# A change to a kernel

A Trainium2 kernel in raw Bass. Each change is traced through the code before it is run; then its result is given, and at the end why.

## The inputs

From the reference program:

~~~python
D_MODEL = 1024
BATCH = 1
SEQ = 512
DEPTH = 1
CHUNK = 64
Q_BLOCK = 128
GLA_HEADS = 4
GLA_DK = 128
GLA_DV = 256
GLA_RANK = 16
GLA_TAU = 16.0
GLA_QK = GLA_HEADS * GLA_DK
GLA_V = GLA_HEADS * GLA_DV
FOX_HEADS = 8
FOX_HD = 128
FOX_W = FOX_HEADS * FOX_HD
N_EXPERTS = 32
TOP_K = 4
D_FF = 1024
SWIGLU_LIMIT = 7.0
SWIGLU_ALPHA = 1.702
MOE_BLOCK = 128
LN_EPS = 1e-5
DEEPNORM_ALPHA = (2 * DEPTH) ** 0.25
DEEPNORM_BETA = (8 * DEPTH) ** -0.25
IN_SPLITS = (GLA_QK, GLA_QK, GLA_V, GLA_RANK, GLA_V, FOX_W, FOX_W, FOX_W, FOX_HEADS, D_MODEL, D_MODEL)
IN_COLS = sum(IN_SPLITS)
kernel_name = "gla_fox_gated_hybrid_moe_deepnorm"
_drawn_inputs = setup_inputs
def setup_inputs(seed: int = 0) -> dict:
    key = jax.random.key(seed)
    ks = jax.random.split(key, 24)
    L, D, E = DEPTH, D_MODEL, N_EXPERTS
    nrm = lambda k, shape: jax.random.normal(k, shape, jnp.float32)
    col_scale = np.ones((IN_COLS,), np.float32)
    off = 2 * GLA_QK
    col_scale[off:off + GLA_V] = DEEPNORM_BETA
    off = 2 * GLA_QK + GLA_V + GLA_RANK + GLA_V + 2 * FOX_W
    col_scale[off:off + FOX_W] = DEEPNORM_BETA
    w_in = nrm(ks[1], (L, D, IN_COLS)) * (D ** -0.5) * jnp.asarray(col_scale)
    return {
        "x": nrm(ks[0], (BATCH, SEQ, D)),
        "ln_in_g": 1.0 + 0.02 * nrm(ks[2], (D,)),
        "ln_in_b": 0.02 * nrm(ks[3], (D,)),
        "w_in": w_in,
        "w_gla_gate_up": nrm(ks[4], (L, GLA_RANK, GLA_QK)) * (GLA_RANK ** -0.5),
        "b_gla_gate": 1.0 + 0.5 * nrm(ks[5], (L, GLA_QK)),
        "g_gla_norm": 1.0 + 0.02 * nrm(ks[6], (L, GLA_DV)),
        "b_forget": 4.0 + 0.5 * nrm(ks[7], (L, FOX_HEADS)),
        "w_gla_proj": nrm(ks[8], (L, GLA_V, D)) * (GLA_V ** -0.5) * DEEPNORM_BETA,
        "w_fox_proj": nrm(ks[9], (L, FOX_W, D)) * (FOX_W ** -0.5) * DEEPNORM_BETA,
        "w_out": nrm(ks[10], (L, D, D)) * (D ** -0.5) * DEEPNORM_BETA,
        "ln_mix_g": 1.0 + 0.02 * nrm(ks[11], (L, D)),
        "ln_mix_b": 0.02 * nrm(ks[12], (L, D)),
        "w_router": nrm(ks[13], (L, D, E)) * (D ** -0.5),
        "b_router": 0.01 * nrm(ks[14], (L, E)),
        "w_gate_up": nrm(ks[15], (L, E, D, 2 * D_FF)) * (D ** -0.5) * DEEPNORM_BETA,
        "b_gate_up": 0.02 * nrm(ks[16], (L, E, 2 * D_FF)),
        "w_down": nrm(ks[17], (L, E, D_FF, D)) * (D_FF ** -0.5) * DEEPNORM_BETA,
        "b_down": 0.02 * nrm(ks[18], (L, E, D)),
        "ln_ffn_g": 1.0 + 0.02 * nrm(ks[19], (L, D)),
        "ln_ffn_b": 0.02 * nrm(ks[20], (L, D)),
    }
def setup_inputs(seed=0):
    import zlib
    import numpy as np
    out = dict(_drawn_inputs(seed))
    spreads = {}
    factors = {'w_gla_gate_up': 4.491,
     'g_gla_norm': 29.232,
     'b_forget': 57.112,
     'b_router': 6.92,
     'b_gate_up': 8.0,
     'b_down': 6.319,
     'ln_ffn_g': 8.042,
     'ln_ffn_b': 8.362,
     'w_fox_proj': 3.687}
    for name, (base, spread) in spreads.items():
        noise = np.random.default_rng([zlib.crc32(name.encode()), seed]).standard_normal(out[name].shape)
        drawn = base * np.exp(spread * noise) if base else spread * noise
        out[name] = __import__('jax').numpy.asarray(drawn.astype(out[name].dtype))
    for name, factor in factors.items():
        out[name] = (out[name] * factor).astype(out[name].dtype)
    return out
~~~

## The kernel

This version passes the check below. Parts that the changes do not touch are left out, as marked.

~~~python
import numpy as np
import concourse.bass as bass
from concourse import mybir
ALU = mybir.AluOpType
ACT = mybir.ActivationFunctionType
F32 = mybir.dt.float32
F32R = mybir.dt.float32r
BF16 = mybir.dt.bfloat16
I32 = mybir.dt.int32
U32 = mybir.dt.uint32
AX_X = mybir.AxisListType.X
P = 128
D = 1024
T = 512
TT = T // P
KT = D // P
# ... lines 17 to 22 left out
E = 32
TOPK = 4
FF = 1024
LIMIT, SLOPE = 7.0, 1.702
EPS = 1e-5
ALPHA = 2.0 ** 0.25
BIG = 4096.0
OVMAX = 16
# ... lines 31 to 42 left out
XRAW, XSPL = 6, 4
# ... lines 44 to 64 left out
GUC, DNC = KT, 4
STEPC = GUC + DNC
# ... lines 67 to 71 left out
class Steps:
    def __init__(self, engine, sem, start):
        self.engine, self.sem, self.start, self.used = engine, sem, start, 0
    def link(self, instruction):
        self.used += 1
        instruction.then_inc(self.sem, 1)
        self.engine.wait_ge(self.sem, self.start + self.used)
    def mark(self, instruction):
        self.used += 1
        instruction.then_inc(self.sem, 1)
    def join(self):
        self.engine.wait_ge(self.sem, self.start + self.used)
def build(nc, a, out):
    base = -(-nc.sbuf_base // 128) * 128
    def at(name, kb, shape, dtype=F32):
        return nc.alloc_sbuf_tensor_at(name, shape, dtype, offset=base + int(kb * 1024))
# ... lines 88 to 124 left out
    bias_hi = at("bias_hi", 179, [P, 768], F32R)
    bias_lo = at("bias_lo", 182, [P, 768], F32R)
    h2 = at("h2", 80, [P, TT, D])
# ... lines 128 to 150 stand in the diff
    raw2 = at("raw2", 128, [P, XRAW - RAW, CE])
    whi2 = at("whi2", 96, [P, CE], F32R)
    wlo2 = at("wlo2", 112, [P, CE], F32R)
    slots = at("slots", 124, [P, TT, P], F32R)
    xg = at("xg", 144, [P, D])
    xT_hi = at("xT_hi", 148, [P, KT, P], F32R)
    xT_lo = at("xT_lo", 152, [P, KT, P], F32R)
# ... lines 158 to 160 left out
    aT_hi = at("aT_hi", 168, [P, KT, P], F32R)
# ... lines 162 to 164 left out
    aT_lo = at("aT_lo", 184, [P, KT, P], F32R)
    acc = at("acc", 80, [P, TT, D])
    ident = at("ident", 192, [P, P])
    suffix = at("suffix", 192.5, [P, P])
    incl = at("incl", 193, [P, P])
    strict = at("strict", 193.5, [P, P])
    ones = at("ones", 194, [P, P])
# ... lines 172 to 174 left out
    iota = at("iota", 195.5, [P, T])
    w_rt = at("w_rt", 197.5, [P, KT, E])
# ... lines 177 to 180 left out
    b_rt = at("b_rt", 201.25, [P, E])
# ... lines 182 to 193 left out
    stats = vec(TT, 12)
    mv = vec(TT, 2)
    rstd = vec(TT)
# ... lines 197 to 204 left out
    tokcode = vec(TT)
# ... lines 206 to 209 left out
    queue = vec(4, 2)
    ovexp = vec(1)
    eps_c = vec(1)
    warm = vec(1)
    ovbase = vec(1)
    gidx = at("gidx", 202.75, [P, 1], U32)
    didx = at("didx", 202.875, [P, 1], U32)
    psA = nc.alloc_psum_tensor("psA", [P, 4, 512], F32)
    psX = nc.alloc_psum_tensor("psX", [P, 4, 512], F32)
# ... lines 219 to 221 left out
    acc_dram = nc.dram_tensor("acc_dram", [T + P, D], F32, kind="Internal").ap()
# ... lines 223 to 226 left out
    S = nc.alloc_semaphore
    const_ready = S("const_ready")
# ... lines 229 to 249 left out
    f_done, f_evac, fneg_zero, fneg_hi, fneg_lo = (
        S("f_done"), S("f_evac"), S("fneg_zero"), S("fneg_hi"), S("fneg_lo"))
    at_score, at_max, at_exp, at_prob, at_turn, at_probT, at_out, at_evac = (
# ... lines 253 to 259 stand in the diff
    slot_ready, tab_done, tab_ready = S("slot_ready"), S("tab_done"), S("tab_ready")
    xg_in, xt_done, xT_hi_s, xT_lo_s = S("xg_in"), S("xt_done"), S("xT_hi_s"), S("xT_lo_s")
    tile_used = S("tile_used")
# ... lines 263 to 266 left out
    wo_done, wo_evac = S("wo_done"), S("wo_evac")
    gu_done, up_ev = S("gu_done"), S("up_ev")
    gate_min, silu_done, act_ready = S("gate_min"), S("silu_done"), S("act_ready")
    aturn_done, aT_hi_s, aT_lo_s = S("aturn_done"), S("aT_hi_s"), S("aT_lo_s")
# ... lines 271 to 274 left out
    acc_out, last_in, last_ready, last_out = S("acc_out"), S("last_in"), S("last_ready"), S("last_out")
    fin_ready, fin_out, over_done = S("fin_ready"), S("fin_out"), S("over_done")
    dve_seq, act_seq, fin_seq = S("dve_seq"), S("act_seq"), S("fin_seq")
    var_ready, std_ready, gsqrt_done = S("var_ready"), S("std_ready"), S("gsqrt_done")
# ... lines 279 to 282 left out
    acc_tiles = acc_dram.rearrange("(t p) d -> t p d", p=P)
# ... lines 284 to 320 left out
    def _(sp):
# ... lines 322 to 340 left out
        for c, (kind, j, source, col) in enumerate(DENSE):
            if c >= RAW:
                o = c - RAW
                sp.wait_ge(hi_ready, o + 1)
                sp.wait_ge(lo_ready, o + 1)
            src = sources[source].rearrange("(k p) c -> p k c", p=P)[:, :, col:col + CW]
            sp.dma_start(raw[:, c % RAW, :].rearrange("p (k c) -> p k c", k=KT), src).then_inc(raw_in[c % RAW], 16)
# ... lines 348 to 352 left out
        def load_gu(e, c, slot):
            sp.dma_start(xraw(slot), w_gu[e, c * P:(c + 1) * P, :]).then_inc(raw_in[slot], 16)
        def load_dn(e, q, slot):
            src = w_dn[e, 2 * q * P:2 * (q + 1) * P, :].rearrange("(k p) c -> p k c", p=P)
            sp.dma_start(xraw(slot).rearrange("p (k c) -> p k c", k=2), src).then_inc(raw_in[slot], 16)
        def after(n):
# ... lines 359 to 365 stand in the diff
                after(c - XRAW)
            load_gu(0, c, c % XRAW)
        def body(i):
            for c in range(STEPC):
                after(tile_no(i, c) - XRAW)
                if c < GUC:
# ... lines 372 to 379 left out
        def finish(n):
            for t in range(TT):
                sp.dma_start(acc[:, t, :], acc_tiles[t]).then_inc(acc_in[t], 16)
            for t in range(TT):
                sp.wait_ge(fin_ready, TT * n + t + 1)
                sp.dma_start(out_tiles[t], acc[:, t, :]).then_inc(fin_out, 16)
            sp.wait_ge(fin_out, 16 * TT * (n + 1))
# ... lines 387 to 403 left out
    def _(pool):
# ... lines 405 to 421 left out
        marks.mark(g.iota(tokcode, [[P, TT]], base=-int(BIG), channel_multiplier=1,
                          allow_small_or_imprecise_dtypes=True))
        marks.mark(g.iota(spare, [[0, 1]], base=T, channel_multiplier=1, allow_small_or_imprecise_dtypes=True))
# ... lines 425 to 444 left out
        build.const_total = marks.used
# ... lines 446 to 455 left out
        for t in range(TT):
            g.dma_start(h2[:, t, :], h_tiles[t]).then_inc(h_back, 16)
        g.dma_start(lnmix_g[:], bcast(a["ln_mix_g"][0])).then_inc(lnmix_in, 16)
        g.dma_start(lnmix_b[:], bcast(a["ln_mix_b"][0])).then_inc(lnmix_in, 16)
        pool.wait_ge(h2_norm, 1)
# ... lines 461 to 473 stand in the diff
            if turned is not None:
                pool.wait_ge(xt_done, turned)
            pool.sem_inc(gathers, 1)
            g.indirect_dma_start(xg[:], None, h2_dram, bass.IndirectOffsetOnAxis(ap=gidx[:, 0:1], axis=0),
                                 bounds_check=token_bound, oob_is_err=False).then_inc(xg_in, 16)
        def scatter(i):
            pool.wait_ge(y_ready, i + 1)
            if isinstance(i, int) and i == 0:
                pool.wait_ge(acc_out, 16 * (TT + 1))
# ... lines 483 to 485 left out
            g.indirect_dma_start(acc_dram, bass.IndirectOffsetOnAxis(ap=didx[:, 0:1], axis=0), y_t[:], None,
                                 bounds_check=row_bound, oob_is_err=True, compute_op=ALU.add).then_inc(y_out, 16)
        def load_bgu(e):
            for part in range(2):
                g.dma_start(bgu[part:P:32, :], bgu_rows[part, e, :].rearrange("(n c) -> n c", c=512)).then_inc(bgu_in, 16)
# ... lines 491 to 506 stand in the diff
                load_bgu(i + 1)
                gather(i + 3, i + 2)
# ... lines 509 to 511 left out
        with pool.Fori(2, E - 1) as i:
            body(i, False)
        body(E - 1, True)
        pool.wait_ge(tab_ready, E + 3)
        pool.wait_ge(y_out, 16 * (E - 1))
        pool.wait_ge(xt_done, E)
# ... lines 518 to 536 left out
    def _(act):
        s_ = nc.scalar
        seq = Steps(act, act_seq, 0)
# ... lines 540 to 546 left out
        def h_hi(t):
            act.wait_ge(h_turned, t + 1)
            ps = psX[:, 2 * (t % 2):2 * (t % 2) + 2, :].rearrange("p b (k c) -> p (b k) c", k=4)
            s_.copy(hT_hi[:, :, t * P:(t + 1) * P], ps).then_inc(hT_hi_s, 1)
        def std(n):
            act.wait_ge(var_ready, n + 1)
            t = n % TT
            s_.activation(rstd[:, t:t + 1], mv[:, t, 1:2], ACT.Sqrt, bias=eps_c).then_inc(std_ready, 1)
# ... lines 555 to 610 left out
        def hook(s):
# ... lines 612 to 653 left out
            if 0 <= q < ATT_SLOTS:
                for b, (h, t) in enumerate(attention_tiles(q)):
                    act.wait_ge(at_max, 2 * q + b + 1)
                    row = probs[:, b, 0:P * (t + 1)]
# ... lines 658 to 677 left out
        for u in range(4):
            pair = slice(2 * u, 2 * u + 2)
            s_.copy(hT_hi[:, pair, :], foxT[:, pair, :]).then_inc(fox_hi, 1)
        for c in range(NPROJ + 2, NCD):
            dense_hi(c)
        def mix_high(i):
            act.wait_ge(dve_half, 2 * (NCD - NPROJ) - KT + i + 1)
            s_.copy(mix_hi[:, i, :], mix[:, i, :]).then_inc(mix_hi_s, 1)
        for i in range(4):
            mix_high(i)
        for j in range(4):
            raw_wait(act, NCD + j)
            act.wait_ge(half_done, 2 * (NCD - SPL + j // 2 + 1))
            s_.copy(wo_high(j), raw[:, (NCD + j) % RAW, :]).then_inc(wo_hi_s, 1)
# ... lines 692 to 695 left out
        mix_high(7)
        def tile_hi(slot, uses, n, c):
# ... lines 698 to 721 stand in the diff
            s_.copy(dst[:], ps).then_inc(sem, 1)
        def silu(i):
            act.wait_ge(gate_min, i + 1)
            s_.activation(act_t[:], gate_t[:], ACT.Silu, scale=SLOPE).then_inc(silu_done, 1)
        def y_evac(i, free):
            act.wait_ge(dn_done, i + 1)
# ... lines 728 to 742 stand in the diff
            silu(i)
            for c in range(XSPL):
                step_hi(i + 1, c)
            y_evac(i - 1, i + 3)
            turned_hi(aturn_done, i + 1, aT_hi, aT_hi_s)
        for t in range(TT):
            final_std(2 * TT + t, t)
        act.wait_ge(var_ready, 3 * TT + 1)
        s_.activation(lstd, lmean[:, 1:2], ACT.Sqrt, bias=eps_f).then_inc(std_ready, 1)
        y_evac(E - 1, E + 3)
        act.wait_ge(routed, 1)
# ... lines 754 to 767 left out
    def _(dve):
        v = nc.vector
        seq = Steps(dve, dve_seq, 0)
        def norm_stats(t, row, chain):
            chain.mark(v.bn_stats(stats[:, t, 0:6], row[:, 0:512]))
            chain.link(v.bn_stats(stats[:, t, 6:12], row[:, 512:1024]))
            v.bn_aggr(mv[:, t, :], stats[:, t, :]).then_inc(var_ready, 1)
        def norm_apply(n, t, row, gain, offset, chain):
            dve.wait_ge(std_ready, n + 1)
            chain.link(v.reciprocal(rstd[:, t:t + 1], rstd[:, t:t + 1]))
            chain.link(v.scalar_tensor_tensor(row, row, mv[:, t, 0:1], gain, ALU.subtract, ALU.mult))
            return v.scalar_tensor_tensor(row, row, rstd[:, t:t + 1], offset, ALU.mult, ALU.add)
# ... lines 780 to 783 left out
        def h_lo(t):
            dve.wait_ge(hT_hi_s, t + 1)
            ps = psX[:, 2 * (t % 2):2 * (t % 2) + 2, :].rearrange("p b (k c) -> p (b k) c", k=4)
            cols = slice(t * P, (t + 1) * P)
# ... lines 788 to 903 left out
        for c in range(NPROJ, NCD):
# ... lines 905 to 907 left out
            else:
                for jj in (2 * (c + 2 - NCD), 2 * (c + 2 - NCD) + 1):
                    dve.wait_ge(wo_hi_s, jj + 1)
                    slot = (NCD + jj) % RAW
                    v.tensor_tensor(raw_lo[:, slot, :], raw[:, slot, :], wo_high(jj).bitcast(F32),
                                    ALU.subtract).then_inc(wo_lo_s, 1)
            for half in range(2):
                i = 2 * j + half
                bank = 2 * (c % 2) + half
                dve.wait_ge(half_done, 2 * c + half + 1)
                if kind == "gp":
                    ins = v.tensor_tensor(mix[:, i, :], mix[:, i, :], psA[:, bank, :], ALU.mult)
                else:
                    seq.link(v.tensor_tensor(szf[:, i, :], szf[:, i, :], psA[:, bank, :], ALU.mult))
                    ins = v.tensor_tensor(mix[:, i, :], mix[:, i, :], szf[:, i, :], ALU.add)
                ins.then_inc(dve_half, 1)
                if kind == "fp" and i >= 1:
                    mix_low(i - 1)
# ... lines 926 to 989 stand in the diff
            ins.then_inc(slot_ready, 1)
        def shift_queue(chain):
            chain.join()
            chain.link(v.tensor_copy(queue[:, 0, :], queue[:, 1, :]))
            chain.link(v.tensor_copy(queue[:, 1, :], queue[:, 2, :]))
# ... lines 995 to 1017 stand in the diff
            v.tensor_tensor(lo[:], ps, hi[:].bitcast(F32), ALU.subtract).then_inc(sem, 1)
        def swiglu_in(i):
            dve.wait_ge(gu_done, i + 1)
            v.tensor_scalar(gate_t[:], psA[:, 0:2, :].rearrange("p b c -> p (b c)"), LIMIT, None,
                            ALU.min).then_inc(gate_min, 1)
            v.tensor_scalar(up_t[:], psA[:, 2:4, :].rearrange("p b c -> p (b c)"), LIMIT, -LIMIT, ALU.min,
                            ALU.max).then_inc(up_ev, 1)
        def swiglu_out(i):
            dve.wait_ge(silu_done, i + 1)
# ... lines 1027 to 1058 stand in the diff
            turned_lo(xT_hi_s, i + 2, xT_hi, xT_lo, xT_lo_s)
            step_lo(i + 1, 0)
            swiglu_out(i)
            for c in range(1, XSPL):
                step_lo(i + 1, c)
            turned_lo(aT_hi_s, i + 1, aT_hi, aT_lo, aT_lo_s)
# ... lines 1065 to 1071 left out
        seq.used = start + body_used * (E - 1)
        dve.wait_ge(y_out, 16 * (E - 1))
        shift_queue(seq)
        v.tensor_scalar(didx[:], queue[:, 0, 0:1], BIG, spare, ALU.add, ALU.min).then_inc(tab_ready, 1)
# ... lines 1076 to 1087 left out
        row = up_t[:]
# ... lines 1089 to 1098 left out
        with dve.If(count > 0):
            with dve.Fori(0, count) as j:
                chain = Steps(dve, dve_seq, start + (DVE_OV_LINKS + 1) * j)
                e = dve.value_load(ovtab[0:1, bass.ds(j, 1)], min_val=0, max_val=E - 1)
                first = dve.value_load(ovtab[0:1, bass.ds(j + OVMAX, 1)], min_val=P, max_val=3 * P)
# ... lines 1104 to 1124 left out
    def _(pe):
        mm = nc.tensor.matmul
# ... lines 1127 to 1131 left out
        def turn(dst, src, done):
            for k in range(KT):
                ins = nc.tensor.transpose(dst[:, k // 4, (k % 4) * P:(k % 4 + 1) * P], src[:, k * P:(k + 1) * P],
                                          ident[:])
            ins.then_inc(done, 1)
        pe.wait_ge(ones_ready, 1)
        pe.wait_ge(lnin_in, 32)
        for b in range(4):
            row = slice(32 * b, 32 * b + 1)
# ... lines 1141 to 1197 left out
        def hook(s):
# ... lines 1199 to 1256 left out
            if s == FSLOT:
                pe.wait_ge(lsf_ready, 1)
                pe.wait_ge(gla_out, GH)
                for t in range(TT):
                    for u in range(t + 1):
                        tri = incl if u == t else ones
                        mm(psX[:, 0, t * FH:(t + 1) * FH], tri[:], lsf[:, u, :], start=u == 0, stop=u == t)
                for r in range(2):
                    for t in range(TT):
                        for u in range(t + 1):
                            tri = incl if u == t else ones
# ... lines 1268 to 1312 left out
        for s in range(4):
            hook(s)
        for c in range(2, NCD):
# ... lines 1316 to 1331 stand in the diff
                dst = psA[:, 2 * (t % 2) + j // 2, (j % 2) * CW:(j % 2 + 1) * CW]
                for k in range(KT):
                    if t == 0 and j == 0:
                        pe.wait_ge(mix_lo_s, k + 1)
# ... lines 1336 to 1376 stand in the diff
        def gate_up(n, c):
            tile_ready(n)
            hi, lo = xsplit(c)
            for b in range(4):
                cols = slice(b * 512, (b + 1) * 512)
                ins = passes(psA[:, b, :], (xT_hi[:, c, :], xT_lo[:, c, :]), (hi[:, cols], lo[:, cols]), c == 0, False)
            ins.then_inc(tile_used, 1)
        def gate_up_bias(i):
# ... lines 1385 to 1388 left out
            ins.then_inc(gu_done, 1)
        def down(n, c, q):
            tile_ready(n)
            hi, lo = xsplit(c)
            for kk in range(2):
                k = 2 * q + kk
                for b in range(2):
                    cols = slice(kk * D + b * 512, kk * D + (b + 1) * 512)
# ... lines 1397 to 1399 left out
        def down_bias(i):
            pe.wait_ge(bdn_in, 32 * (i + 1))
            for b in range(2):
                rows = slice(32 * b, 32 * b + 2)
# ... lines 1404 to 1410 stand in the diff
            pe.wait_ge(xT_lo_s, x + 1)
            turn(psT, act_t, aturn_done)
# ... lines 1413 to 1445 stand in the diff
            turn_a(i, i + 1)
        body(1)
        with pe.Fori(2, E) as i:
            body(i)
        split_ready(aT_hi_s, aT_lo_s, E)
# ... lines 1451 to 1488 left out
~~~

## The check

Each version is built for the chip and then run in the instruction-level simulator with its race detector on. The run must end, and the outputs must be finite and agree with the reference within bounds. A version can fail by a data race, a semaphore race, a deadlock, NaN or inf, wrong values, a read of memory that it has not written, or a refusal by the build. The simulator fills memory that was never written with NaN and refuses most reads of bytes that still belong to an earlier tile. The race detector takes semaphore waits and drains, with what follows from them, as order. Queue order serves between TensorE's matmuls and transposes, except in the row-tile case below; on another engine it does not order a compute instruction's write after an earlier compute instruction's read, whatever the distance. It also counts as data races, when nothing orders them, two engines on one PSUM bank and 32-partition quadrant, reads included; two matmuls from different row tiles of one tiling mode into one bank and quadrant; and two Pool instructions in which different Q7 cores both read or both write the same 16 partitions, the cores being counted from each operand's start partition. A wait on an engine's compute instruction covers its earlier compute instructions. Most reads of SBUF or PSUM bytes last written under another tensor's name are refused, padding included.

## Change 1, to the kernel above

~~~diff
--- before.py
+++ after.py
@@ -128,23 +128,24 @@
     lnmix_g = at("lnmix_g", 160, [P, D])
     lnmix_b = at("lnmix_b", 164, [P, D])
     h2T = at("h2T", 128, [P, KT, T])
-    posm = at("posm", 104, [P, TT, E + 2])
-    vals = at("vals", 105, [P, TT, E + 2, 4], F32R)
-    gval = at("gval", 126, [P, TT, E])
-    logits = at("logits", 112, [P, TT, E])
-    top_v = at("top_v", 113, [P, TT, 8])
-    top_i = at("top_i", 113.25, [P, TT, 8], U32)
-    top_f = at("top_f", 113.5, [P, TT, 8])
-    gate_e = at("gate_e", 113.75, [P, TT, TOPK])
-    gate_s = at("gate_s", 114, [P, TT])
-    gate_r = at("gate_r", 114.25, [P, TT])
-    gates = at("gates", 114.5, [P, TT, TOPK])
-    hot = at("hot", 115, [P, 3, TT, E, TOPK])
-    member3 = at("member3", 121, [P, TT, 3 * E])
-    posb = at("posb", 122.5, [P, TT, E])
-    ovflag = at("ovflag", 123, [3 * E, 1])
-    ovpre = at("ovpre", 123.25, [3 * E, 1])
-    ovhot = at("ovhot", 123.5, [3 * E, OVMAX])
+    posm = at("posm", 188, [P, TT, E + 2])
+    vals = at("vals", 189, [P, TT, E + 2, 4], F32R)
+    gval = at("gval", 168, [P, TT, E])
+    posb = at("posb", 169, [P, TT, E])
+    member3 = at("member3", 169.5, [P, TT, 3 * E])
+    ovflag = at("ovflag", 171, [3 * E, 1])
+    ovpre = at("ovpre", 171.125, [3 * E, 1])
+    ovhot = at("ovhot", 171.25, [3 * E, OVMAX])
+    top_v = at("top_v", 171.5, [P, TT, 8])
+    top_i = at("top_i", 171.625, [P, TT, 8], U32)
+    top_f = at("top_f", 171.75, [P, TT, 8])
+    hot = at("hot", 176, [P, E, TOPK])
+    weight = at("weight", 176.5, [P, TT, E])
+    logitsT = at("logitsT", 179, [E, P])
+    logits = at("logits", 179.5, [P, TT, E])
+    gate_s = at("gate_s", 187, [P, TT])
+    gate_r = at("gate_r", 187.125, [P, TT])
+    blank = at("blank", 187.25, [1, P])
     ovtab = at("ovtab", 108, [1, 2 * OVMAX + 1], I32)
     lnffn_g = at("lnffn_g", 120, [P, D])
     lnffn_b = at("lnffn_b", 172, [P, D])
@@ -253,7 +254,10 @@
         S("at_score"), S("at_max"), S("at_exp"), S("at_prob"), S("at_turn"), S("at_probT"),
         S("at_out"), S("at_evac"))
     h2_norm, h2_turned, h2T_evac, h2_out = S("h2_norm"), S("h2_turned"), S("h2T_evac"), S("h2_out")
-    lg_done, ge_in, ge_exp = S("lg_done"), S("ge_in"), S("ge_exp")
+    lg_done, lg_out, lg_turned = S("lg_done"), S("lg_out"), S("lg_turned")
+    ge_in, ge_exp = S("ge_in"), S("ge_exp")
+    blank_ready = S("blank_ready")
+    counts_in, placed, vals_ready, counts_done = S("counts_in"), S("placed"), S("vals_ready"), S("counts_done")
     mem_ready, pos_done, flag_ready, pre_done, ovhot_ready, ovlist_done, routed = (
         S("mem_ready"), S("pos_done"), S("flag_ready"), S("pre_done"), S("ovhot_ready"),
         S("ovlist_done"), S("routed"))
@@ -359,7 +363,7 @@
             sp.wait_ge(lo_ready, NCD + n + 1)
         for c in range(GUC):
             if c < RAW:
-                sp.wait_ge(wo_done, TT)
+                sp.wait_ge(wo_done, 2 * TT)
             elif c < XRAW:
                 sp.wait_ge(lg_done, TT)
             else:
@@ -461,13 +465,10 @@
         pool.wait_ge(bias_out, 64)
         g.memset(xg[:], 0.0).then_inc(const_ready, 1)
         for t in range(TT):
-            pool.wait_ge(h2_norm, t + 1)
+            pool.wait_ge(h2_norm, 2 * (t + 1))
             g.dma_start(h2_tiles[t], h2[:, t, :]).then_inc(h2_out, 16)
         pool.wait_ge(h2_out, 16 * TT)
         pool.wait_ge(const_ready, build.const_total + 1)
-        for t in range(TT):
-            g.dma_start(acc_tiles[t], h2[:, t, :]).then_inc(acc_out, 16)
-        g.dma_start(acc_tiles[TT], h2[:, 0, :]).then_inc(acc_out, 16)
         token_bound, row_bound = pool.to_reg(T - 1), pool.to_reg(T + P - 1)
         def gather(tables, turned):
             pool.wait_ge(tab_ready, tables)
@@ -491,16 +492,18 @@
         def load_bdn(e):
             for part in range(2):
                 g.dma_start(bdn[part:64:32, :], bdn_rows[part, e, :].rearrange("(n c) -> n c", c=512)).then_inc(bdn_in, 16)
-        gather(1, None)
         load_bgu(0)
         load_bdn(0)
+        gather(2, None)
+        for t in range(TT):
+            g.dma_start(acc_tiles[t], h2[:, t, :]).then_inc(acc_out, 16)
+        g.dma_start(acc_tiles[TT], h2[:, 0, :]).then_inc(acc_out, 16)
+        pool.wait_ge(gu_done, 1)
+        load_bgu(1)
+        gather(3, 2)
         pool.wait_ge(routed, 1)
         g.dma_start(lnffn_g[:], bcast(a["ln_ffn_g"][0])).then_inc(lnffn_in, 16)
         g.dma_start(lnffn_b[:], bcast(a["ln_ffn_b"][0])).then_inc(lnffn_in, 16)
-        gather(2, 1)
-        pool.wait_ge(gu_done, 1)
-        load_bgu(1)
-        gather(3, 2)
         def body(i, last):
             if not last:
                 pool.wait_ge(gu_done, i + 1)
@@ -698,24 +701,39 @@
             xraw_wait(act, slot, uses)
             if isinstance(n, int) and n < XSPL:
                 if n == 0:
-                    act.wait_ge(wo_done, TT)
+                    act.wait_ge(wo_done, 2 * TT)
             else:
                 act.wait_ge(tile_used, n - XSPL + 1)
             s_.copy(xsplit(c)[0], xraw(slot)).then_inc(hi_ready, 1)
         def step_hi(i, c):
             tile_hi(tile_slot(c), tile_uses(i, c), tile_no(i, c), c)
+        def h2_turned_out(t):
+            for half in range(2):
+                act.wait_ge(h2_turned, 2 * t + half + 1)
+                ps = psX[:, 2 + half, :].rearrange("p (k c) -> p k c", k=4)
+                s_.copy(h2T[:, 4 * half:4 * half + 4, t * P:(t + 1) * P], ps).then_inc(h2T_evac, 1)
+        def logits_out(t):
+            act.wait_ge(lg_done, t + 1)
+            if t >= 1:
+                act.wait_ge(lg_turned, t)
+            s_.copy(logitsT[:], psX[0:E, 0, 0:P]).then_inc(lg_out, 1)
+        def gate_exp(t):
+            act.wait_ge(ge_in, t + 1)
+            s_.activation(weight[:, t, :], logits[:, t, :], ACT.Exp).then_inc(ge_exp, 1)
+        std(TT)
         for t in range(TT - 1):
-            std(TT + t)
-        for t in range(TT):
-            if t == TT - 2:
-                std(2 * TT - 1)
-            act.wait_ge(h2_turned, t + 1)
-            ps = psX[:, 2 * (t % 2):2 * (t % 2) + 2, :].rearrange("p b (k c) -> p (b k) c", k=4)
-            s_.copy(h2T[:, :, t * P:(t + 1) * P], ps).then_inc(h2T_evac, 1)
-        act.wait_ge(ge_in, 1)
-        s_.activation(gate_e[:], gate_e[:], ACT.Exp).then_inc(ge_exp, 1)
-        for c in range(XSPL):
-            tile_hi(c, 1, c, c)
+            h2_turned_out(t)
+            std(TT + t + 1)
+            logits_out(t)
+            if t < TT - 2:
+                gate_exp(t)
+        h2_turned_out(TT - 1)
+        tile_hi(0, 1, 0, 0)
+        gate_exp(TT - 2)
+        logits_out(TT - 1)
+        tile_hi(1, 1, 1, 1)
+        gate_exp(TT - 1)
+        tile_hi(2, 1, 2, 2)
         def turned_hi(done, count, dst, sem):
             act.wait_ge(done, count)
             ps = psT.rearrange("p b (k c) -> p (b k) c", k=4)
@@ -728,15 +746,27 @@
             act.wait_ge(tab_ready, free)
             s_.activation(y_t[:], psD.rearrange("p b c -> p (b c)"), ACT.Copy,
                           scale=queue[:, 0, 1:2]).then_inc(y_ready, 1)
-        turned_hi(xt_done, 1, xT_hi, xT_hi_s)
+        act.wait_ge(xt_done, 1)
+        s_.copy(xT_hi[:], psA[:, 0:2, :].rearrange("p b (k c) -> p (b k) c", k=4)).then_inc(xT_hi_s, 1)
+        tile_hi(3, 1, 3, 3)
         for c in range(XSPL, GUC):
             tile_hi(c % XRAW, c // XRAW + 1, c, c)
         for c in range(XSPL):
             step_hi(1, c)
         turned_hi(xt_done, 2, xT_hi, xT_hi_s)
         silu(0)
+        for c in range(XSPL, XSPL + 3):
+            step_hi(1, c)
         turned_hi(aturn_done, 1, aT_hi, aT_hi_s)
-        with act.Fori(1, E) as i:
+        for c in range(XSPL + 3, STEPC):
+            step_hi(1, c)
+        turned_hi(xt_done, 3, xT_hi, xT_hi_s)
+        silu(1)
+        for c in range(XSPL):
+            step_hi(2, c)
+        y_evac(0, 4)
+        turned_hi(aturn_done, 2, aT_hi, aT_hi_s)
+        with act.Fori(2, E) as i:
             for c in range(XSPL, STEPC):
                 step_hi(i, c)
             turned_hi(xt_done, i + 2, xT_hi, xT_hi_s)
@@ -926,64 +956,87 @@
         mix_low(KT - 1)
         dve.wait_ge(h_back, 16 * TT)
         dve.wait_ge(lnmix_in, 32)
-        for t in range(TT + 1):
-            if t < TT:
-                dve.wait_ge(wo_done, t + 1)
-                product = psA[:, 2 * (t % 2):2 * (t % 2) + 2, :].rearrange("p b c -> p (b c)")
-                v.scalar_tensor_tensor(h2[:, t, :], h2[:, t, :], ALPHA, product, ALU.mult,
+        seq.mark(v.memset(vals[:].bitcast(F32), 0.0))
+        seq.mark(v.memset(posm[:], -1.0))
+        seq.mark(v.memset(queue, 0.0))
+        v.memset(blank[:], 0.0).then_inc(blank_ready, 1)
+        def mix_norm(t):
+            for half in range(2):
+                cols = slice(512 * half, 512 * (half + 1))
+                dve.wait_ge(wo_done, 2 * t + half + 1)
+                v.scalar_tensor_tensor(h2[:, t, cols], h2[:, t, cols], ALPHA, psA[:, 2 * (t % 2) + half, :], ALU.mult,
                                        ALU.add).then_inc(wo_evac, 1)
-                dve.wait_ge(wo_evac, t + 1)
-                norm_stats(t, h2[:, t, :], seq)
-            if t >= 1:
-                norm_apply(TT + t - 1, t - 1, h2[:, t - 1, :], lnmix_g[:], lnmix_b[:], seq).then_inc(h2_norm, 1)
+                dve.wait_ge(wo_evac, 2 * t + half + 1)
+                seq.mark(v.bn_stats(stats[:, t, 6 * half:6 * half + 6], h2[:, t, cols]))
+            seq.join()
+            v.bn_aggr(mv[:, t, :], stats[:, t, :]).then_inc(var_ready, 1)
+            dve.wait_ge(std_ready, TT + t + 1)
+            seq.link(v.reciprocal(rstd[:, t:t + 1], rstd[:, t:t + 1]))
+            for half in range(2):
+                cols = slice(512 * half, 512 * (half + 1))
+                row = h2[:, t, cols]
+                seq.link(v.scalar_tensor_tensor(row, row, mv[:, t, 0:1], lnmix_g[:, cols], ALU.subtract, ALU.mult))
+                v.scalar_tensor_tensor(row, row, rstd[:, t:t + 1], lnmix_b[:, cols], ALU.mult,
+                                       ALU.add).then_inc(h2_norm, 1)
+        shape = [P, E, TOPK]
+        def choose(t):
+            dve.wait_ge(lg_turned, t + 1)
+            seq.link(v.tensor_tensor(logits[:, t, :], psX[:, 1, t * E:(t + 1) * E], b_rt[:], ALU.add))
+            seq.link(v.max(top_v[:, t, :], logits[:, t, :]))
+            seq.link(v.max_index(top_i[:, t, :], top_v[:, t, :], logits[:, t, :]))
+            seq.link(v.tensor_copy(top_f[:, t, :], top_i[:, t, :]))
+            seq.link(v.tensor_tensor(hot[:], iota[:, 0:E].unsqueeze(2).broadcast_to(shape),
+                                     top_f[:, t, 0:TOPK].unsqueeze(1).broadcast_to(shape), ALU.is_equal))
+            v.tensor_reduce(member3[:, t, 0:E], hot[:], AX_X, ALU.add).then_inc(mem_ready, 1)
+            dve.wait_ge(mem_ready, t + 1)
+            seq.mark(v.tensor_scalar(posb[:, t, :], member3[:, t, 0:E], BIG, -BIG, ALU.mult, ALU.add))
+            v.tensor_scalar(logits[:, t, :], logits[:, t, :], top_v[:, t, 0:1], None, ALU.subtract).then_inc(ge_in, 1)
+        def weigh(t):
+            seq.mark(v.tensor_scalar(vals[:, t, 0:E, 0], member3[:, t, 0:E], tokcode[:, t:t + 1], None, ALU.mult))
+            dve.wait_ge(ge_exp, t + 1)
+            seq.link(v.tensor_tensor(weight[:, t, :], weight[:, t, :], member3[:, t, 0:E], ALU.mult))
+            seq.link(v.tensor_reduce(gate_s[:, t:t + 1], weight[:, t, :], AX_X, ALU.add))
+            seq.link(v.reciprocal(gate_r[:, t:t + 1], gate_s[:, t:t + 1]))
+            seq.link(v.tensor_scalar(gval[:, t, :], weight[:, t, :], gate_r[:, t:t + 1], 1.0 / (SLOPE * ALPHA), ALU.mult,
+                                     ALU.mult))
+            seq.link(v.tensor_copy(vals[:, t, 0:E, 2], gval[:, t, :]))
+            return v.tensor_tensor(vals[:, t, 0:E, 3], gval[:, t, :], vals[:, t, 0:E, 2].bitcast(F32), ALU.subtract)
+        def place(t):
+            seq.join()
+            dve.wait_ge(pos_done, max(t + 1, 2))
+            seq.link(v.tensor_tensor(posm[:, t, 0:E], posb[:, t, :], psX[:, 1, P + t * E:P + (t + 1) * E], ALU.add))
+            v.tensor_scalar(slots[:, t, :], iota[:, 0:P], posm[:, t, 0:1], None, ALU.is_equal).then_inc(placed, 1)
         def tile_lo(slot, n, c):
             dve.wait_ge(hi_ready, NCD + n + 1)
             hi, lo = xsplit(c)
             v.tensor_tensor(lo, xraw(slot), hi.bitcast(F32), ALU.subtract).then_inc(lo_ready, 1)
         def step_lo(i, c):
             tile_lo(tile_slot(c), tile_no(i, c), c)
-        dve.wait_ge(wo_done, TT)
-        seq.mark(v.memset(vals[:].bitcast(F32), 0.0))
-        seq.mark(v.memset(posm[:], -1.0))
-        dve.wait_ge(lg_done, TT)
-        for t in range(TT):
-            seq.mark(v.tensor_tensor(logits[:, t, :], psA[:, 0, t * E:(t + 1) * E], b_rt[:], ALU.add))
+        dve.wait_ge(const_ready, build.const_total)
+        mix_norm(0)
+        mix_norm(1)
+        choose(0)
+        seq.mark(weigh(0))
+        mix_norm(2)
+        choose(1)
+        seq.mark(weigh(1))
+        dve.wait_ge(wo_done, 2 * TT - 1)
+        place(0)
+        place(1)
+        mix_norm(3)
+        choose(2)
+        place(2)
+        tile_lo(0, 0, 0)
+        choose(3)
+        place(3)
+        seq.mark(weigh(2))
+        dve.wait_ge(xT_hi_s, 1)
+        v.tensor_tensor(xT_lo[:], psA[:, 0:2, :].rearrange("p b (k c) -> p (b k) c", k=4), xT_hi[:].bitcast(F32),
+                        ALU.subtract).then_inc(xT_lo_s, 1)
+        tile_lo(1, 1, 1)
+        seq.mark(weigh(3))
         seq.join()
-        for t in range(TT):
-            seq.mark(v.max(top_v[:, t, :], logits[:, t, :]))
-        seq.join()
-        for t in range(TT):
-            seq.mark(v.max_index(top_i[:, t, :], top_v[:, t, :], logits[:, t, :]))
-            last = v.tensor_scalar(gate_e[:, t, :], top_v[:, t, 0:TOPK], top_v[:, t, 0:1], None, ALU.subtract)
-        last.then_inc(ge_in, 1)
-        seq.join()
-        seq.link(v.tensor_copy(top_f[:], top_i[:]))
-        dve.wait_ge(ge_exp, 1)
-        seq.link(v.tensor_reduce(gate_s[:], gate_e[:], AX_X, ALU.add))
-        seq.link(v.reciprocal(gate_r[:], gate_s[:]))
-        for t in range(TT):
-            seq.mark(v.tensor_scalar(gates[:, t, :], gate_e[:, t, :], gate_r[:, t:t + 1], 1.0 / (SLOPE * ALPHA), ALU.mult,
-                                     ALU.mult))
-        seq.join()
-        dve.wait_ge(const_ready, build.const_total)
-        shape = [P, TT, E, TOPK]
-        seq.link(v.tensor_tensor(hot[:, 0], iota[:, 0:E].unsqueeze(1).unsqueeze(3).broadcast_to(shape),
-                                 top_f[:, :, 0:TOPK].unsqueeze(2).broadcast_to(shape), ALU.is_equal))
-        seq.mark(v.tensor_tensor(hot[:, 2], hot[:, 0], gates[:].unsqueeze(2).broadcast_to(shape), ALU.mult))
-        seq.link(v.tensor_reduce(member3[:, :, 0:E], hot[:, 0], AX_X, ALU.add))
-        v.tensor_copy(member3[:, :, E:2 * E], member3[:, :, 0:E])
-        v.tensor_copy(member3[:, :, 2 * E:3 * E], member3[:, :, 0:E]).then_inc(mem_ready, 1)
-        seq.link(v.tensor_reduce(gval[:], hot[:, 2], AX_X, ALU.add))
-        seq.link(v.tensor_copy(vals[:, :, 0:E, 2], gval[:]))
-        seq.mark(v.tensor_tensor(vals[:, :, 0:E, 3], gval[:], vals[:, :, 0:E, 2].bitcast(F32), ALU.subtract))
-        for t in range(TT):
-            seq.mark(v.tensor_scalar(vals[:, t, 0:E, 0], member3[:, t, 0:E], tokcode[:, t:t + 1], None, ALU.mult))
-        seq.link(v.tensor_scalar(posb[:], member3[:, :, 0:E], BIG, -BIG, ALU.mult, ALU.add))
-        tile_lo(0, 0, 0)
-        tile_lo(1, 1, 1)
-        dve.wait_ge(pos_done, 1)
-        seq.link(v.tensor_tensor(posm[:, :, 0:E], posb[:],
-                                 psA[:, 1, 0:TT * E].rearrange("p (t e) -> p t e", t=TT), ALU.add))
+        v.tensor_copy(gate_s[:], gate_s[:]).then_inc(vals_ready, 1)
         def slot_rows(e, rows):
             for t in range(TT):
                 ins = v.tensor_scalar(slots[:, t, :], rows, posm[:, t, e], None, ALU.is_equal)
@@ -995,23 +1048,12 @@
             chain.link(v.tensor_copy(queue[:, 2, :], queue[:, 3, :]))
         def take_table(x, chain):
             dve.wait_ge(tab_done, x + 1)
-            if not (isinstance(x, int) and x == 0):
-                dve.wait_ge(xg_in, 16 * x)
+            if not (isinstance(x, int) and x <= 1):
+                dve.wait_ge(xg_in, 16 * (x - 1))
             chain.mark(v.tensor_reduce(queue[:, 3, 1:2], psD[:, 0, 2:4], AX_X, ALU.add))
             chain.link(v.tensor_copy(queue[:, 3, 0:1], psD[:, 0, 0:1]))
             chain.mark(v.tensor_scalar(didx[:], queue[:, 0, 0:1], BIG, spare, ALU.add, ALU.min))
             v.tensor_scalar(gidx[:], psD[:, 0, 0:1], BIG, None, ALU.add).then_inc(tab_ready, 1)
-        slot_rows(slice(0, 1), iota[:, 0:P])
-        seq.link(v.memset(queue, 0.0))
-        take_table(0, seq)
-        seq.link(v.tensor_scalar(ovflag[:], psA[0:3 * E, 2, 0:1], ovbase[0:3 * E], None, ALU.is_gt))
-        v.tensor_copy(ovpre[:], ovflag[:]).then_inc(flag_ready, 1)
-        dve.wait_ge(pre_done, 1)
-        seq.link(v.tensor_copy(ovpre[:], psA[0:3 * E, 2, 1:2]))
-        v.tensor_scalar(ovhot[:], iota[0:3 * E, 0:OVMAX], ovpre[:], ovflag[:], ALU.is_equal,
-                        ALU.mult).then_inc(ovhot_ready, 1)
-        dve.wait_ge(ovlist_done, 1)
-        v.tensor_copy(ovtab[:], psA[0:1, 3, 0:2 * OVMAX + 1]).then_inc(routed, 1)
         def turned_lo(hi_sem, count, hi, lo, sem):
             dve.wait_ge(hi_sem, count)
             ps = psT.rearrange("p b (k c) -> p (b k) c", k=4)
@@ -1027,32 +1069,55 @@
             dve.wait_ge(up_ev, i + 1)
             v.scalar_tensor_tensor(act_t[:], up_t[:], 1.0, act_t[:], ALU.add, ALU.mult).then_inc(act_ready, 1)
         tile_lo(2, 2, 2)
-        turned_lo(xT_hi_s, 1, xT_hi, xT_lo, xT_lo_s)
-        tile_lo(3, 3, 3)
+        take_table(0, seq)
         slot_rows(slice(1, 2), iota[:, 0:P])
+        for c in range(3, 5):
+            tile_lo(c % XRAW, c, c)
         shift_queue(seq)
         take_table(1, seq)
         slot_rows(slice(2, 3), iota[:, 0:P])
-        for c in range(XSPL, GUC):
+        for c in range(5, GUC):
             tile_lo(c % XRAW, c, c)
         shift_queue(seq)
         take_table(2, seq)
-        for c in range(XSPL):
-            step_lo(1, c)
+        step_lo(1, 0)
         swiglu_in(0)
         turned_lo(xT_hi_s, 2, xT_hi, xT_lo, xT_lo_s)
+        step_lo(1, 1)
         swiglu_out(0)
-        turned_lo(aT_hi_s, 1, aT_hi, aT_lo, aT_lo_s)
+        step_lo(1, 2)
+        step_lo(1, 3)
         seq.join()
         start = seq.used
         def body(i, chain):
+            first = isinstance(i, int) and i == 1
             slot_rows(bass.ds(i + 2, 1), iota[:, 0:P])
-            for c in range(XSPL, XSPL + 5):
+            step_lo(i, XSPL)
+            if first:
+                turned_lo(aT_hi_s, 1, aT_hi, aT_lo, aT_lo_s)
+                v.tensor_copy(member3[:, :, E:2 * E], member3[:, :, 0:E])
+                v.tensor_copy(member3[:, :, 2 * E:3 * E], member3[:, :, 0:E]).then_inc(counts_in, 1)
+            for c in range(XSPL + 1, XSPL + 5):
                 step_lo(i, c)
-            if not (isinstance(i, int) and i == 1):
+                if first and c == XSPL + 2:
+                    dve.wait_ge(counts_done, 1)
+                    v.tensor_scalar(ovflag[:], psX[0:3 * E, 1, 0:1], ovbase[0:3 * E], None,
+                                    ALU.is_gt).then_inc(flag_ready, 1)
+                    dve.wait_ge(flag_ready, 1)
+                    v.tensor_copy(ovpre[:], ovflag[:]).then_inc(flag_ready, 1)
+                if first and c == XSPL + 3:
+                    dve.wait_ge(pre_done, 1)
+                    v.tensor_copy(ovpre[:], psX[0:3 * E, 1, 1:2]).then_inc(ovhot_ready, 1)
+                    dve.wait_ge(ovhot_ready, 1)
+                    v.tensor_scalar(ovhot[:], iota[0:3 * E, 0:OVMAX], ovpre[:], ovflag[:], ALU.is_equal,
+                                    ALU.mult).then_inc(ovhot_ready, 1)
+            if not first:
                 dve.wait_ge(y_out, 16 * (i - 1))
             shift_queue(chain)
             take_table(i + 2, chain)
+            if first:
+                dve.wait_ge(ovlist_done, 1)
+                v.tensor_copy(ovtab[:], psX[0:1, 1, 4:4 + 2 * OVMAX + 1]).then_inc(routed, 1)
             for c in range(XSPL + 5, STEPC):
                 step_lo(i, c)
             swiglu_in(i)
@@ -1316,16 +1381,54 @@
             for half in range(2):
                 chunk_half(c, half)
                 hook(2 * c + half)
-        def turn_h2(t):
-            pe.wait_ge(h2_norm, t + 1)
+        def turn_h2(t, half):
+            pe.wait_ge(h2_norm, 2 * t + half + 1)
+            if t >= 1:
+                pe.wait_ge(h2T_evac, 2 * (t - 1) + half + 1)
+            for k in range(4):
+                cols = slice((4 * half + k) * P, (4 * half + k + 1) * P)
+                ins = nc.tensor.transpose(psX[:, 2 + half, k * P:(k + 1) * P], h2[:, t, cols], ident[:])
+            ins.then_inc(h2_turned, 1)
+        def route(t):
+            if t >= 1:
+                pe.wait_ge(lg_out, t)
+            for k in range(KT):
+                if k % 4 == 0:
+                    pe.wait_ge(h2T_evac, 2 * t + k // 4 + 1)
+                ins = mm(psX[0:E, 0, 0:P], w_rt[:, k, :], h2T[:, k, t * P:(t + 1) * P], start=k == 0, stop=k == KT - 1)
+            ins.then_inc(lg_done, 1)
+        def turn_logits(t):
+            pe.wait_ge(lg_out, t + 1)
+            if t >= 1:
+                pe.wait_ge(mem_ready, t)
             if t >= 2:
-                pe.wait_ge(h2T_evac, t - 1)
-            turn(psX[:, 2 * (t % 2):2 * (t % 2) + 2, :], h2[:, t, :], h2_turned)
+                pe.wait_ge(placed, t)
+            nc.tensor.transpose(psX[:, 1, t * E:(t + 1) * E], logitsT[:], ident[0:E, 0:E]).then_inc(lg_turned, 1)
+        def positions(t):
+            pe.wait_ge(mem_ready, t + 1)
+            if t == 0:
+                pe.wait_ge(mem_ready, 2)
+            for u in range(t + 1):
+                tri = strict if u == t else ones
+                ins = mm(psX[:, 1, P + t * E:P + (t + 1) * E], tri[:], member3[:, u, 0:E], start=u == 0, stop=u == t)
+            ins.then_inc(pos_done, 1)
+        def pick(t):
+            pe.wait_ge(placed, t + 1)
+            if t == 0:
+                pe.wait_ge(wo_evac, 2 * (TT - 1))
+                pe.wait_ge(blank_ready, 1)
+                for b in range(2):
+                    mm(psA[:, b, :], blank[:], iota[0:1, :], start=True, stop=False)
+            for k in range(KT):
+                ins = mm(psA[:, k // 4, (k % 4) * P:(k % 4 + 1) * P], h2[:, t, k * P:(k + 1) * P],
+                         slots[:, t, :].bitcast(F32), start=False, stop=t == TT - 1 and k % 4 == 3)
+            if t == TT - 1:
+                ins.then_inc(xt_done, 1)
         pe.wait_ge(dve_half, 2 * (NCD - NPROJ))
         pe.wait_ge(wo_lo_s, 4)
         for t in range(TT):
             if t >= 2:
-                pe.wait_ge(wo_evac, t - 1)
+                pe.wait_ge(wo_evac, 2 * (t - 1))
             for j in range(4):
                 hi = wo_high(j).rearrange("p (k c) -> p k c", k=KT)
                 lo = raw_lo[:, (NCD + j) % RAW, :].rearrange("p (k c) -> p k c", k=KT)
@@ -1336,41 +1439,51 @@
                     tok = slice(t * P, (t + 1) * P)
                     ins = passes(dst, (mix_hi[:, k, tok], mix_lo[:, k, tok]), (hi[:, k, :], lo[:, k, :]),
                                  k == 0, k == KT - 1)
-            ins.then_inc(wo_done, 1)
-            if t >= 2:
-                turn_h2(t - 2)
-        turn_h2(TT - 2)
-        for t in range(TT):
-            if t == TT - 2:
-                turn_h2(TT - 1)
-            pe.wait_ge(h2T_evac, t + 1)
-            if t == 0:
-                pe.wait_ge(wo_evac, TT - 1)
-            for k in range(KT):
-                ins = mm(psA[:, 0, t * E:(t + 1) * E], h2T[:, k, t * P:(t + 1) * P], w_rt[:, k, :], start=k == 0,
-                         stop=k == KT - 1)
-            ins.then_inc(lg_done, 1)
-        pe.wait_ge(mem_ready, 1)
-        for t in range(TT):
-            for u in range(t + 1):
-                tri = strict if u == t else ones
-                mm(psA[:, 1, t * E:(t + 1) * E], tri[:], member3[:, u, 0:E], start=u == 0, stop=u == t)
-        for t in range(TT):
-            ins = mm(psA[0:3 * E, 2, 0:1], member3[:, t, :], ones[:, 0:1], start=t == 0, stop=t == TT - 1)
-        ins.then_inc(pos_done, 1)
+                if j % 2 == 1:
+                    ins.then_inc(wo_done, 1)
+                if j == 0 and t >= 2:
+                    turn_logits(t - 2)
+                if j == 2 and t >= 1:
+                    turn_h2(t - 1, 0)
+                    turn_h2(t - 1, 1)
+                if j == 2 and t == TT - 1:
+                    positions(0)
+                    positions(1)
+            if t >= 1:
+                route(t - 1)
+        pick(0)
+        turn_h2(TT - 1, 0)
+        turn_logits(TT - 2)
+        turn_h2(TT - 1, 1)
+        route(TT - 1)
+        positions(2)
+        turn_logits(TT - 1)
+        pick(1)
+        pick(2)
+        positions(3)
+        pick(3)
         def table(x, e):
-            pe.wait_ge(slot_ready, x + 1)
+            if isinstance(x, int) and x == 0:
+                pe.wait_ge(vals_ready, 1)
+            else:
+                pe.wait_ge(slot_ready, x)
             for t in range(TT):
                 ins = mm(psD[:, 0, 0:4], slots[:, t, :], vals[:, t, e, :], start=t == 0, stop=t == TT - 1)
             ins.then_inc(tab_done, 1)
-        table(0, 0)
-        pe.wait_ge(flag_ready, 1)
-        mm(psA[0:3 * E, 2, 1:2], strict[0:3 * E, 0:3 * E], ovflag[:], start=True, stop=True).then_inc(pre_done, 1)
-        pe.wait_ge(ovhot_ready, 1)
-        mm(psA[0:1, 3, 0:OVMAX], ovexp[0:3 * E], ovhot[:], start=True, stop=True)
-        mm(psA[0:1, 3, OVMAX:2 * OVMAX], ovbase[0:3 * E], ovhot[:], start=True, stop=True)
-        mm(psA[0:1, 3, 2 * OVMAX:2 * OVMAX + 1], ovflag[:], ones[0:3 * E, 0:1], start=True,
-           stop=True).then_inc(ovlist_done, 1)
+        def overflow_counts():
+            pe.wait_ge(counts_in, 1)
+            for t in range(TT):
+                ins = mm(psX[0:3 * E, 1, 0:1], member3[:, t, :], ones[:, 0:1], start=t == 0, stop=t == TT - 1)
+            ins.then_inc(counts_done, 1)
+        def overflow_ranks():
+            pe.wait_ge(flag_ready, 2)
+            mm(psX[0:3 * E, 1, 1:2], strict[0:3 * E, 0:3 * E], ovflag[:], start=True, stop=True).then_inc(pre_done, 1)
+        def overflow_list():
+            pe.wait_ge(ovhot_ready, 2)
+            mm(psX[0:1, 1, 4:4 + OVMAX], ovexp[0:3 * E], ovhot[:], start=True, stop=True)
+            mm(psX[0:1, 1, 4 + OVMAX:4 + 2 * OVMAX], ovbase[0:3 * E], ovhot[:], start=True, stop=True)
+            mm(psX[0:1, 1, 4 + 2 * OVMAX:5 + 2 * OVMAX], ovflag[:], ones[0:3 * E, 0:1], start=True,
+               stop=True).then_inc(ovlist_done, 1)
         def tile_ready(n):
             pe.wait_ge(hi_ready, NCD + n + 1)
             pe.wait_ge(lo_ready, NCD + n + 1)
@@ -1404,7 +1517,7 @@
                 ins = mm(psD[:, b, :], ones_r[rows, :], bdn[rows, :], start=False, stop=True)
             ins.then_inc(dn_done, 1)
         def turn_x(x):
-            pe.wait_ge(xg_in, 16 * (x + 1))
+            pe.wait_ge(xg_in, 16 * x)
             turn(psT, xg, xt_done)
         def turn_a(i, x):
             pe.wait_ge(act_ready, i + 1)
@@ -1413,33 +1526,45 @@
         def split_ready(hi_sem, lo_sem, n):
             pe.wait_ge(hi_sem, n)
             pe.wait_ge(lo_sem, n)
-        turn_x(0)
         split_ready(xT_hi_s, xT_lo_s, 1)
-        pe.wait_ge(routed, 1)
         for c in range(GUC):
             gate_up(c, c)
-            if c == 0:
+            if c == 1:
+                table(0, 0)
+            if c == 3:
+                pe.wait_ge(tab_ready, 1)
                 table(1, 1)
             if c == GUC - 2:
                 pe.wait_ge(tab_ready, 2)
                 table(2, 2)
         gate_up_bias(0)
         turn_x(1)
-        turn_a(0, 1)
         def body(i):
+            first = isinstance(i, int) and i == 1
             split_ready(xT_hi_s, xT_lo_s, i + 1)
             pe.wait_ge(up_ev, i)
             for c in range(GUC):
                 gate_up(tile_no(i, c), c)
+                if first:
+                    if c == 2:
+                        turn_a(0, 1)
+                    if c == 4:
+                        overflow_counts()
+                    if c == 5:
+                        overflow_ranks()
                 if c == GUC - 2:
+                    if first:
+                        overflow_list()
                     pe.wait_ge(tab_ready, i + 2)
-                    if not (isinstance(i, int) and i == 1):
+                    if not first:
                         pe.wait_ge(y_ready, i - 1)
                     table(i + 2, bass.ds(i + 2, 1))
             gate_up_bias(i)
             split_ready(aT_hi_s, aT_lo_s, i)
             turn_x(i + 1)
             pe.wait_ge(tab_ready, i + 3)
+            if first:
+                pe.wait_ge(routed, 1)
             for q in range(DNC):
                 down(tile_no(i, GUC + q), GUC + q, q)
             down_bias(i - 1)
~~~

### Trace

1. Hunks in order.
- SBUF: routing tensors move. posm 188, vals 189, gval 168, posb 169, member3 169.5, ov* 171–171.5, top_* 171.5–171.9, hot 176 (now [P,E,4]). New: weight 176.5, logitsT 179, logits 179.5, gate_s/gate_r 187, blank 187.25.
- Seven new semaphores plus blank_ready.
- SP: wo_done wait 4 → 8.
- Pool: h2_norm waits doubled; acc_dram copies move behind `gather(2, None)`; the expert-0 gather goes; lnffn loads move later.
- ACT: h2T evacuated per half from psX banks 2, 3; logitsT from bank 0; per-tile exp; xT_hi from psA 0:2; expert 1 peeled.
- DVE: mix_norm/choose/weigh/place per tile; xg_in counts drop by one; overflow work moves into `body(1)` on psX bank 1.
- PE: turn_h2, route, turn_logits, positions, pick interleaved; slot_ready and xg_in counts drop by one; turn_a(0) and the overflow matmuls move into `body(1)`.

2. Counts. wo_done rises at j=1 and j=3, giving 8 in all, which matches `2 * TT` on SP and ACT. h2_norm, wo_evac, h2_turned and h2T_evac each rise twice per tile. Tile 2 waits `wo_evac` 2 before reusing psA 0, 1; tile 3 waits 4 before banks 2, 3. These agree.

3. Does the routing interleave deadlock?
- t=1, j=2: turn_h2(0) needs h2_norm 2, from mix_norm(0), which needs wo_done 2 and std(4), first on ACT.
- t=2, j=0: turn_logits(0) needs lg_out 1. ACT passes std(5) first, which needs var_ready 6 from mix_norm(1), which needs wo_done 4 from t=1.
- t=3: turn_logits(1) needs lg_out 2, behind std(6), behind mix_norm(2) and wo_done 6. positions(0) needs mem_ready 2 from choose(1); place(0) needs pos_done 2.
- Tail: turn_logits(2) needs lg_out 3 (behind std(7), mix_norm(3), wo_done 8) and placed 2. logits_out(3) sits behind gate_exp(2), whose ge_in 3 comes from choose(2). turn_logits(3) needs placed 3, from place(2) after positions(2). pick(3) needs placed 4.
Every wait is fed by an instruction earlier in this chain, so no cycle forms.

4. psX bank 1, PE writes against DVE reads. choose(0) reads, turn_logits(1) waits mem_ready 1. choose(1) reads, positions(0) waits mem_ready 2. place(0), place(1) read, turn_logits(2) waits placed 2. choose(2) → positions(2) waits mem_ready 3. place(2) → turn_logits(3) waits placed 3. choose(3) → positions(3) waits mem_ready 4. Each positions group opens with `start=u == 0` and completes before another group opens. Closed by these waits.

5. Banks 0, 2, 3 and logitsT. `route(t)` waits lg_out t before rewriting bank 0. `logits_out(t)` waits lg_turned t before rewriting logitsT. turn_h2(t, half) waits h2T_evac 2(t−1)+half+1. The transpose takes [32,128] to [128,32] with a 32×32 identity, shapes consistent.

6. pick. psA 0, 1 last held tile 2, freed at wo_evac 6 = `2 * (TT - 1)`. mix_norm(3) reads banks 2, 3 only. The blank matmul with `start=True` zeroes all 512 columns and sets the bits, so the later matmuls add. blank is written by the memset and waited by blank_ready. ACT reads after xt_done 1, DVE after xT_hi_s 1, and gate_up(0) waits for both. `slot_rows(slice(1, 2))` rewrites slots after take_table(0) has waited tab_done 1, and that table matmul follows all picks on PE.

7. DVE neighbours. The memsets of vals, posm and queue are marked and covered by the `seq.join()` in mix_norm(0). hot is rewritten in choose(t+1) after `dve.wait_ge(mem_ready, t + 1)`. posb is read after the join in place. vals_ready follows a join covering weigh(3). Ordered throughout.

8. Tables and gathers. Table 0 raises tab_ready to 1, table 1 to 2, and `gather(2, None)` gives xg_in 16, which turn_x(1) (16·1) and take_table(2) (16·(2−1)) wait for. gidx of table 1 is rewritten over table 0's only after PE's `tab_ready` 1 wait and tab_done 2. `gather(3, 2)` waits xt_done 2. Any other uses of `gathers` and the overflow loop's counts are left out.

9. Reaching turn_a(0). ACT runs step_hi(1, 4..6) before `turned_hi(aturn_done, 1, aT_hi, aT_hi_s)`. Expert 1's tiles follow the eight of expert 0, so c=6 is n=14 and waits tile_used 11, given by gate_up n=10 (c=2). That needs step_lo(1, 2), which precedes `body(1)` on DVE. turn_a(0, 1) follows at c==2 with act_ready 1 and xT_lo_s 2 both given earlier. The ACT copy into aT_hi therefore runs.

10. Do the new addresses survive until their last read? `aT_hi = at("aT_hi", 168, [P, KT, P], F32R)` is 8·128·4 = 4096 B, KiB 168–172. member3 is 4·96·4 = 1536 B, KiB 169.5–171, wholly inside it. `s_.copy(dst[:], ps).then_inc(sem, 1)` writes all of aT_hi. In `body(1)` DVE then runs:
- `turned_lo(aT_hi_s, 1, aT_hi, aT_lo, aT_lo_s)`, which waits aT_hi_s 1, so the aT_hi write is complete;
- `v.tensor_copy(member3[:, :, E:2 * E], member3[:, :, 0:E])`.
member3[:, 0, 0:32] lies at byte 1536 of aT_hi (its k=3 block). It was last written as member3 in choose(0), then overwritten as aT_hi. The read is ordered after that write by the semaphore, so it is not a race; it reads bytes last written under another tensor's name, which the check refuses. In the passing version member3 sat at 121 and both copies ran before any expert. The line runs on every schedule, since `first` is true for the peeled `body(1)`.

11. What would follow. The two copies, ovflag, ovpre and ovhot (171–171.3) would overwrite aT_hi before down() reads it for expert 0, again under other names, and the overflow counts would be formed from activations. All of this comes after step 10.

12. Remaining overlaps.
- gval, posb and top_* inside aT_hi are last read in weigh(3)/place(3), before vals_ready, which PE waits before turn_a.
- gate_s, gate_r and blank lie in aT_lo (184–188); that first write follows aT_hi_s, hence vals_ready and pick(0).
- vals is 2176 B from 189, below ident at 192; posm is 544 B from 188.
- logitsT and logits (179–180) overlap bias_hi (179–182). The only printed wait on bias_out is on Pool; the bias DMA and any other wait on it are left out.
- The earlier holders of slots (124), of 176–180 and of 187–192, and the places of psT and psD, are left out.

13. Weighing. No deadlock, count mismatch or bank conflict shows in the printed lines up to `body(1)`. A race on the reused addresses in step 12 is possible but rests on omitted lines. The member3 read in step 10 is certain on every schedule and comes before the aT_hi corruption and any wrong value. The forecast is a refused read of memory that holds another tensor's data.

Verdict before the run: it reads memory that it has not written, or goes out of bounds (chance of passing: 3 in 100).

### Result

The version read memory that it had not written, or went out of bounds.

~~~text
RuntimeError: Attempt to read data for sbuf tensor member3_97 (id: 54) accessed memory that's potentially conflicting with
  - aT_hi_124 (line 87, 
~~~

## Trying a fix

Step 10 found it: `member3_97 (id: 54)` is the read, `aT_hi_124` the overwriting tensor; the message is cut after `line 87,`. The repair must copy the counts before `swiglu_out(0)` to 121 and move step 11's `ovflag`, `ovpre`, `ovhot` to 123, space free until `routed`.

~~~diff
--- before.py
+++ after.py
@@ -133,8 +133,9 @@
     gval = at("gval", 168, [P, TT, E])
     posb = at("posb", 169, [P, TT, E])
-    member3 = at("member3", 169.5, [P, TT, 3 * E])
-    ovflag = at("ovflag", 171, [3 * E, 1])
-    ovpre = at("ovpre", 171.125, [3 * E, 1])
-    ovhot = at("ovhot", 171.25, [3 * E, OVMAX])
+    member3 = at("member3", 169.5, [P, TT, E])
+    ovmember = at("ovmember", 121, [P, TT, 3 * E])
+    ovflag = at("ovflag", 123, [3 * E, 1])
+    ovpre = at("ovpre", 123.25, [3 * E, 1])
+    ovhot = at("ovhot", 123.5, [3 * E, OVMAX])
     top_v = at("top_v", 171.5, [P, TT, 8])
     top_i = at("top_i", 171.625, [P, TT, 8], U32)
@@ -1085,4 +1086,7 @@
         turned_lo(xT_hi_s, 2, xT_hi, xT_lo, xT_lo_s)
         step_lo(1, 1)
+        for part in range(3):
+            ins = v.tensor_copy(ovmember[:, :, part * E:(part + 1) * E], member3[:, :, 0:E])
+        ins.then_inc(counts_in, 1)
         swiglu_out(0)
         step_lo(1, 2)
@@ -1096,6 +1100,4 @@
             if first:
                 turned_lo(aT_hi_s, 1, aT_hi, aT_lo, aT_lo_s)
-                v.tensor_copy(member3[:, :, E:2 * E], member3[:, :, 0:E])
-                v.tensor_copy(member3[:, :, 2 * E:3 * E], member3[:, :, 0:E]).then_inc(counts_in, 1)
             for c in range(XSPL + 1, XSPL + 5):
                 step_lo(i, c)
@@ -1474,5 +1476,5 @@
             pe.wait_ge(counts_in, 1)
             for t in range(TT):
-                ins = mm(psX[0:3 * E, 1, 0:1], member3[:, t, :], ones[:, 0:1], start=t == 0, stop=t == TT - 1)
+                ins = mm(psX[0:3 * E, 1, 0:1], ovmember[:, t, :], ones[:, 0:1], start=t == 0, stop=t == TT - 1)
             ins.then_inc(counts_done, 1)
         def overflow_ranks():
~~~

The copies finish before `act_ready` 1, which leads to `turn_a` and the `aT_hi` write, so `member3` is read while still its own. The passing version used 121 to 123.6 between `wo_done` and `routed`; the new writes follow `wo_done` 8, and the `lnffn_g` load still waits for `routed`. `counts_in` still rises once, earlier. The remaining risk is a second fault that the refused read hid, in the left-out addresses or the overflow loop. Chance of passing: 80 in 100.

The patched version passed the check.

The run confirms the cure: each tensor is read under its own name. The copies now stand before `swiglu_out(0)`, three where there were two; the rest of the overflow work stays in `body(1)`. The address moves and earlier copies were not tested apart, and the patched version was not run on a chip. "The repair must copy" is too strong: any space free until the last overflow read would do in place of 121, and a `member3` placed in bytes that no other tensor writes before its last read would need no earlier copy. That 121 and 123 are free rests partly on left-out lines.

## Why change 1 failed

The rule is the checker's: most reads of bytes last written under another tensor's name are refused, and this `tensor_copy`'s read of `member3` is one. In the original kernel member3 sat at 121, was copied during routing, and was finished with before `routed`, for which PE waited before expert 0.

The code shows that a chip would be harmed: the overflow counts would be formed from activations, and the copies would overwrite aT_hi before expert 0's down matmuls (not run).

The trace in hindsight. Step 10 decided it: the byte ranges, the `aT_hi_s` wait and the refused copy all recount correctly. Some details elsewhere are false, and those named here do not touch the verdict. Step 1 lists `logits`, `gate_s` and `gate_r` as new; the diff only moves them, and the new ones in that list are `weight`, `logitsT` and `blank`. Step 1 also counts seven new semaphores plus `blank_ready`; the diff adds six (`lg_out`, `lg_turned`, `counts_in`, `placed`, `vals_ready`, `counts_done`) plus `blank_ready`. Step 12 puts the last read of top_* in weigh(3)/place(3); it is in choose(3), still before `vals_ready`.

Step 11's second fault, ovflag, ovpre and ovhot inside aT_hi, was never reached (not run); the patched version lacks it, having moved them to 123–123.6.

Step 12's doubts over logitsT and logits on bias_hi, slots, 176–180 and 187–192 rested on left-out lines, as did step 8's note on `gathers` and step 9's tile number 14, since `tile_no` is not printed. The patched version keeps those addresses and counts, so the simulator accepts them.

To carry over. When a change moves a hand-placed tensor or defers work that uses it, compute its byte range. Compare its first write with the last use of every tensor that held those bytes before, and its last read and last write with the first write of every tensor that holds them next.
